# A change to a kernel

A Trainium2 kernel in Tile for eight cores. Each change is traced through the code before it is run; then its result is given, and at the end why.

## The inputs

From the reference program:

~~~python
D_MODEL = 1024
BATCH = 1
SEQ = 256
DEPTH = 2
GRID_W = 64
CTX_LEN = 256
ATTN_HEADS = 4
ATTN_HEAD_DIM = 64
ATTN_V_DIM = 2 * ATTN_HEAD_DIM
ATTN_WIDTH = ATTN_HEADS * ATTN_V_DIM
CONV_WIDTH = D_MODEL // 4
CONV_K = 3
POOL_WIDTH = D_MODEL // 4
POOL_WINDOWS = (2, 4, 8, 16)
POOL_GROUPS = len(POOL_WINDOWS)
POOL_GROUP_DIM = POOL_WIDTH // POOL_GROUPS
MIX_WIDTH = ATTN_WIDTH + CONV_WIDTH + POOL_WIDTH
D_FF = 2816
ROPE_BASE = 10000.0
Q_BLOCK = 128
N_MOD = 9
EPS = 1e-6
COL_SIZES = (ATTN_WIDTH, ATTN_WIDTH, ATTN_WIDTH, CONV_WIDTH, CONV_WIDTH, CONV_WIDTH, POOL_WIDTH)
COL_SPLITS = tuple(int(v) for v in np.cumsum(COL_SIZES)[:-1])
IN_COLS = sum(COL_SIZES)
kernel_name = "hymba_diffattn_conv_pool_macaron_dit"
_drawn_inputs = setup_float32
def setup_float32(seed: int = 0) -> dict:
    key = jax.random.key(0)
    ks = jax.random.split(key, 20)
    def n(k, shape, s):
        return jax.random.normal(k, shape, jnp.float32) * s
    return {
        "x": n(ks[0], (BATCH, SEQ, D_MODEL), 1.0),
        "c": n(ks[1], (BATCH, D_MODEL), 1.0),
        "ctx": n(ks[2], (BATCH, CTX_LEN, D_MODEL), 1.0),
        "c_ctx": n(ks[3], (D_MODEL,), 1.0),
        "norm_w": 1.0 + n(ks[4], (DEPTH, 3, D_MODEL), 0.1),
        "w_mod": n(ks[5], (DEPTH, D_MODEL, N_MOD * D_MODEL), 0.5 * D_MODEL ** -0.5),
        "b_mod": n(ks[6], (DEPTH, N_MOD * D_MODEL), 0.02),
        "ffn1_w_gu": n(ks[7], (DEPTH, D_MODEL, 2 * D_FF), D_MODEL ** -0.5),
        "ffn1_w_down": n(ks[8], (DEPTH, D_FF, D_MODEL), D_FF ** -0.5),
        "ffn2_w_gu": n(ks[9], (DEPTH, D_MODEL, 2 * D_FF), D_MODEL ** -0.5),
        "ffn2_w_down": n(ks[10], (DEPTH, D_FF, D_MODEL), D_FF ** -0.5),
        "w_in": n(ks[11], (DEPTH, D_MODEL, IN_COLS), D_MODEL ** -0.5),
        "w_out": n(ks[12], (DEPTH, MIX_WIDTH, D_MODEL), MIX_WIDTH ** -0.5),
        "q_norm_w": 1.0 + n(ks[13], (DEPTH, ATTN_HEAD_DIM), 0.1),
        "k_norm_w": 1.0 + n(ks[14], (DEPTH, ATTN_HEAD_DIM), 0.1),
        "lambda_qk": n(ks[15], (DEPTH, 4, ATTN_HEAD_DIM), 0.1),
        "subln_w": 1.0 + n(ks[16], (DEPTH, ATTN_V_DIM), 0.1),
        "conv_w": n(ks[17], (DEPTH, CONV_K, CONV_WIDTH), CONV_K ** -0.5),
        "pool_w": n(ks[18], (DEPTH, POOL_GROUPS, POOL_GROUP_DIM, POOL_GROUP_DIM), POOL_GROUP_DIM ** -0.5),
        "pool_scale": 1.0 + n(ks[19], (DEPTH, POOL_WIDTH), 0.1),
    }
def setup_float32(seed=0):
    import zlib
    import numpy as np
    out = dict(_drawn_inputs(seed))
    spreads = {}
    factors = {'q_norm_w': 5.227, 'k_norm_w': 5.438, 'lambda_qk': 8.0, 'pool_scale': 3.214}
    for name, (base, spread) in spreads.items():
        noise = np.random.default_rng([zlib.crc32(name.encode()), seed]).standard_normal(out[name].shape)
        drawn = base * np.exp(spread * noise) if base else spread * noise
        out[name] = __import__('jax').numpy.asarray(drawn.astype(out[name].dtype))
    for name, factor in factors.items():
        out[name] = (out[name] * factor).astype(out[name].dtype)
    return out
def setup_inputs():
    return {k: jnp.asarray(v).astype(jnp.bfloat16) for k, v in setup_float32(0).items()}
~~~

## The kernel

This version passes the check below.

~~~python
import math
import ml_dtypes
import numpy as np
import concourse.bass as bass
from concourse import mybir
F32 = mybir.dt.float32
BF = mybir.dt.bfloat16
ACT = mybir.ActivationFunctionType
ALU = mybir.AluOpType
AX = mybir.AxisListType
MESH = ("core_a", "core_b", "hbm")
EPS = 1e-6
T = 256
SWAP16 = [(i + 16) % 32 for i in range(32)]
def input_shard_spec():
    return {
        "x": (None, None, MESH),
        "ctx": (None, None, MESH),
        "c": (None, MESH),
        "c_ctx": (MESH,),
        "norm_w": (None, None, MESH),
        "w_mod": (None, MESH, None),
        "ffn1_w_down": (None, MESH, None),
        "ffn2_w_down": (None, MESH, None),
        "w_out": (None, None, MESH),
        "conv_w": (None, None, MESH),
    }
def _bf(a):
    return np.ascontiguousarray(a.astype(ml_dtypes.bfloat16))
def _consts():
    ident = np.eye(128, dtype=np.float32)
    blk = np.kron(np.eye(2), np.ones((64, 64)))
    ones = np.ones((128, 128))
    hot = np.zeros((128, 144))
    hot[:72] = np.kron(np.eye(72), np.ones((1, 2))) / 8.0
    cb = _bf(np.concatenate([ident, blk, ones, hot], axis=1))
    inv = 10000.0 ** (-np.arange(16, dtype=np.float32) / 16)
    t = np.arange(T)
    pos = [(t // 64).astype(np.float32), (t % 64).astype(np.float32)]
    cs = np.zeros((128, 2, T), np.float32)
    for p in range(128):
        d = p % 64
        ax, half, j = d // 32, (d % 32) // 16, d % 16
        ang = pos[ax] * inv[j]
        cs[p, 0] = np.cos(ang)
        cs[p, 1] = np.sin(ang) * (-1.0 if half == 0 else 1.0)
    pm = np.zeros((4, T, T), np.float32)
    for g, win in enumerate((2, 4, 8, 16)):
        for q in range(T):
            lo, hi = max(q - win // 2, 0), min(q + win // 2, T)
            pm[g, lo:hi, q] = 1.0 / (hi - lo)
            pm[g, q, q] -= 1.0
    pm = _bf(pm.reshape(4, 2, 128, T).transpose(0, 2, 1, 3).reshape(4 * 128, 2 * T))
    return cb, cs.reshape(128, 2 * T), pm
def kernel(tc, ins, outs):
    nc = tc.nc
    out = outs[0]
    V, S, PE, G, SP = nc.vector, nc.scalar, nc.tensor, nc.gpsimd, nc.sync
    cb_np, cs_np, pm_np = _consts()
    cb_d = nc.inline_tensor(cb_np, name="cst_bf")
    cs_d = nc.inline_tensor(cs_np, name="cst_rope")
    pm_d = nc.inline_tensor(pm_np, name="cst_pool")
    from contextlib import ExitStack
    es = ExitStack()
    with es:
        es.enter_context(nc.allow_non_contiguous_dma(reason="small vectors"))
        wp = es.enter_context(tc.sbuf_pool(name="weights", bufs=1))
        rp = es.enter_context(tc.sbuf_pool(name="recv", bufs=1))
        cp = es.enter_context(tc.sbuf_pool(name="const", bufs=1))
        ap = es.enter_context(tc.sbuf_pool(name="acts", bufs=2))
        pg = es.enter_context(tc.psum_pool(name="pg", bufs=2))
        pd = es.enter_context(tc.psum_pool(name="pd", bufs=2))
        pr = es.enter_context(tc.psum_pool(name="pr", bufs=2))
        pid = SP.partition_id()
        hd = pid // 2
        vhalf = V.partition_id() % 2
        cb = cp.tile([128, 528], BF, name="cb")
        ident, blk, ones, hot = cb[:, 0:128], cb[:, 128:256], cb[:, 256:384], cb[:, 384:528]
        cvec = cp.tile([128, 2], BF, name="cvec")
        S.dma_start(out=cvec[:, 0:1], in_=ins["c"].rearrange("o p -> p o"))
        S.dma_start(out=cvec[:, 1:2], in_=ins["c_ctx"].rearrange("(p o) -> p o", o=1))
        S.dma_start(out=cb[:], in_=cb_d[:, :])
        xin = {}
        for s, nm in (("c", "ctx"), ("x", "x")):
            xin[s] = cp.tile([128, 2, 128], BF, name="xin_" + s)
            S.dma_start(out=xin[s][:], in_=ins[nm][0].rearrange("(t p) d -> p t d", p=128))
        wm = {}
        def load_mod(l, i0, n):
            t = wp.tile([128, n * 1024], BF, name=f"wm{l}{i0}", tag=f"wm{i0}")
            SP.dma_start(out=t[:], in_=ins["w_mod"][l][:, i0 * 1024:(i0 + n) * 1024])
            wm[(l, i0)] = t
        gu, wd, wi, wo, wcp = {}, {}, {}, {}, {}
        def load_gu(l, f):
            src = ins[f"ffn{f}_w_gu"][l].rearrange("(k p) f -> p k f", p=128)
            t = wp.tile([128, 8, 2, 352], BF, name=f"gu{l}{f}", tag="gu1" if f == 1 else f"gu{l}2")
            for k in range(0, 8, 4):
                for h in range(2):
                    SP.dma_start(out=t[:, k:k + 4, h, :], in_=src[:, k:k + 4, bass.ds(pid * 352 + h * 2816, 352)])
            gu[(l, f)] = t
        def load_wd(l, f):
            t = wp.tile([128, 3, 1024], BF, name=f"wd{l}{f}", tag="wd1" if f == 1 else f"wd{l}2")
            src = ins[f"ffn{f}_w_down"][l]
            SP.dma_start(out=t[:, 0:2, :], in_=src[0:256].rearrange("(k p) f -> p k f", p=128))
            SP.dma_start(out=t[0:96, 2, :], in_=src[256:352])
            wd[(l, f)] = t
        def load_wi(l):
            t = wp.tile([128, 8, 512], BF, name=f"wi{l}")
            src = ins["w_in"][l].rearrange("(k p) f -> p k f", p=128)
            for j in range(3):
                SP.dma_start(out=t[:, :, j * 128:(j + 1) * 128], in_=src[:, :, bass.ds(hd * 128 + j * 512, 128)])
            for j in range(4):
                SP.dma_start(out=t[:, :, 384 + j * 32:416 + j * 32], in_=src[:, :, bass.ds(pid * 32 + (1536 + j * 256), 32)])
            wi[l] = t
        def load_wo(l):
            t = wp.tile([128, 4, 128], BF, name=f"wo{l}")
            src = ins["w_out"][l]
            SP.dma_start(out=t[:], in_=src[0:512].rearrange("(k p) f -> p k f", p=128))
            t2 = wp.tile([64, 8, 128], BF, name=f"wcp{l}")
            SP.dma_start(out=t2[0:32], in_=src[512:768].rearrange("(r p) f -> p r f", p=32))
            t3 = wp.tile([128, 2, 128], BF, name=f"wpl{l}")
            SP.dma_start(out=t3[:], in_=src[768:1024].rearrange("(q p) f -> p q f", p=128))
            B = cp.tile([128, 2, 128], BF, name=f"pw{l}")
            V.memset(B[:], 0.0)
            pwv = ins["pool_w"][l].rearrange("(q g) c d -> g c q d", g=2)
            SP.dma_start(out=B[0:64, :, 0:64], in_=pwv[0])
            SP.dma_start(out=B[64:128, :, 64:128], in_=pwv[1])
            wo[l], wcp[l] = t, t2
            return t3, B
        load_mod(0, 0, 3)
        nw = cp.tile([128, 6], BF, name="nw")
        S.dma_start(out=nw[:], in_=ins["norm_w"].rearrange("l j p -> p (l j)"))
        bm = cp.tile([72, 2, 128], BF, name="bm")
        S.dma_start(out=bm[:], in_=ins["b_mod"].rearrange("l (t p) -> t l p", p=128))
        qkw = cp.tile([128, 2, 2], BF, name="qkw")
        for i in range(2):
            S.dma_start(out=qkw[i * 64:(i + 1) * 64, 0, :], in_=ins["q_norm_w"].rearrange("l d -> d l"))
            S.dma_start(out=qkw[i * 64:(i + 1) * 64, 1, :], in_=ins["k_norm_w"].rearrange("l d -> d l"))
        cw = cp.tile([32, 6], BF, name="cw")
        S.dma_start(out=cw[:], in_=ins["conv_w"].rearrange("l k c -> c (l k)"))
        slw = cp.tile([128, 2], BF, name="slw")
        S.dma_start(out=slw[:], in_=ins["subln_w"].rearrange("l e -> e l"))
        psc = cp.tile([128, 2, 2], BF, name="psc")
        S.dma_start(out=psc[:], in_=ins["pool_scale"].rearrange("l (q p) -> p l q", p=128))
        lqk = cp.tile([128, 2, 2, 2, 64], BF, name="lqk")
        S.dma_start(
            out=lqk[:].rearrange("p l a b d -> p (l a b d)"),
            in_=ins["lambda_qk"].rearrange("l j d -> (l j d)").unsqueeze(0).to_broadcast([128, 512]),
        )
        load_gu(0, 1)
        load_wd(0, 1)
        rope = cp.tile([128, 2, T], F32, name="rope")
        SP.dma_start(out=rope[:].rearrange("p a t -> p (a t)"), in_=cs_d[:, :])
        load_mod(0, 3, 6)
        load_wi(0)
        poolm = cp.tile([128, 2, T], BF, name="poolm")
        SP.dma_start(out=poolm[:].rearrange("p a t -> p (a t)"), in_=pm_d[bass.ds(hd * 128, 128), :])
        wo_parts = {0: load_wo(0)}
        load_gu(0, 2)
        load_wd(0, 2)
        load_mod(1, 0, 3)
        load_mod(1, 3, 6)
        load_gu(1, 1)
        load_wd(1, 1)
        load_wi(1)
        wo_parts[1] = load_wo(1)
        load_gu(1, 2)
        load_wd(1, 2)
        shared = []
        def rtile(shape, dt, name):
            t = rp.tile(shape, dt, name=name)
            shared.append(t)
            return t
        rmod = {
            (0, 0): rtile([128, 8, 6], F32, "rm00"),
            (0, 3): rtile([128, 8, 12], F32, "rm03"),
            (1, 0): rtile([128, 8, 6], F32, "rm10"),
            (1, 3): rtile([128, 8, 12], F32, "rm13"),
        }
        ru, rs_, ra2a, ratt, rcp = {}, {}, {}, {}, {}
        for s in "cx":
            for j in range(2):
                ru[(s, j)] = rtile([128, 8, 258], BF, f"ru{s}{j}")
                rs_[(s, j)] = rtile([128, 8, 2], F32, f"rst{s}{j}")
            ru[(s, 2)], rs_[(s, 2)] = ru[(s, 0)], rs_[(s, 0)]
            ra2a[(s, 0)] = ra2a[(s, 1)] = rtile([128, 8, T], BF, f"ra{s}")
            ratt[s] = rtile([128, 8, 128], BF, f"rat{s}")
            rcp[s] = rtile([64, 8, T], BF, f"rcp{s}")
        rfin = rtile([128, 2, 8, 128], BF, "rfin")
        NS = 64
        cc = es.enter_context(
            tc.collective(replica_groups=[list(range(8))], shared_outs=[t[:] for t in shared], sems=NS)
        )
        sem_i = iter(cc.sems)
        def send(dst, src, **pat):
            sm = next(sem_i)
            inc = cc.remote_dma_broadcast_einops(dst, src, remote_sem=sm, **pat)
            cc.wait_inc(sm, inc, acquire=[dst])
        AG = dict(repeat="R p f -> S p R f")
        A2A = dict(rearrange="R p S f -> S p R f")
        sc = cp.tile([128, 2], BF, name="sc")
        S.activation(sc[:], cvec[:], ACT.Silu)
        mod = {}
        def mods(l, i0, n):
            w = wm[(l, i0)]
            ps = pd.tile([128, n, 8, 2], F32, tag="pd", name="ps_mod")
            flat = ps[:].rearrange("p i s b -> p (i s b)")
            PE.matmul(flat, lhsT=bm[:, l, :], rhs=hot[0:72, i0 * 16:(i0 + n) * 16], start=True, stop=False,
                      skip_group_check=True)
            for t in range(n * 8):
                PE.matmul(flat[:, t * 2:t * 2 + 2], lhsT=w[:, t * 128:(t + 1) * 128], rhs=sc[:], start=False,
                          stop=t == n * 8 - 1, skip_group_check=True)
            part = cp.tile([128, 8, n, 2], F32, name=f"mp{l}{i0}")
            V.tensor_copy(part[:], ps[:].rearrange("p i s b -> p s i b"))
            r = rmod[(l, i0)]
            send(r[:], part[:].rearrange("p s i b -> p s (i b)"), **A2A)
            m = cp.tile([128, n, 2], F32, name=f"mod{l}{i0}")
            V.tensor_reduce(m[:].rearrange("p i b -> p (i b)"), r[:].rearrange("p r f -> p f r"), axis=AX.X, op=ALU.add)
            for i in range(n):
                mod[(l, i0 + i)] = m[:, i, :]
        scal = {}
        def mod_scalars(l, j):
            a = cp.tile([128, 2], F32, name=f"a{l}{j}")
            V.tensor_scalar(a[:], mod[(l, 3 * j + 1)], 1.0, nwf[:, l * 3 + j:l * 3 + j + 1], op0=ALU.add, op1=ALU.mult)
            g = mod[(l, 3 * j + 2)]
            if j != 1:
                g2 = cp.tile([128, 2], F32, name=f"g{l}{j}")
                V.tensor_scalar(g2[:], g, 0.5, None, op0=ALU.mult)
                g = g2[:]
            scal[(l, j)] = (a, g)
        col = {"x": 0, "c": 1}
        h = {}
        for s in "cx":
            ps = pr.tile([128, T], BF, tag="pr", name="ps_x")
            for t in range(2):
                PE.transpose(ps[:, t * 128:(t + 1) * 128], xin[s][:, t, :], ident)
            h[s] = ap.tile([128, T], F32, tag="h" + s, name="h")
            V.tensor_copy(h[s][:], ps[:])
        nwf = cp.tile([128, 6], F32, name="nwf")
        V.tensor_copy(nwf[:], nw[:])
        identf = cp.tile([128, 128], F32, name="identf")
        V.tensor_copy(identf[:], ident)
        onesf = cp.tile([128, 128], F32, name="onesf")
        V.memset(onesf[:], 1.0)
        nhalf = cp.tile([128, 4], F32, name="nhalf")
        V.memset(nhalf[:], -0.5)
        def rsqrt(src, n, eps, tag, scale=None):
            y = ap.tile([128, n], F32, tag="rq" + tag, name="rq")
            if scale is None:
                V.tensor_scalar(y[:], src, eps, None, op0=ALU.add)
            else:
                V.tensor_scalar(y[:], src, scale, eps, op0=ALU.mult, op1=ALU.add)
            z = ap.tile([128, n], F32, tag="rz" + tag, name="rz")
            G.tensor_tensor(z[:], y[:], nhalf[:, 0:n], op=ALU.pow)
            return z
        mods(0, 0, 3)
        mod_scalars(0, 0)
        def send_u(l, j, s):
            a, _ = scal[(l, j)]
            b = col[s]
            u = ap.tile([128, 258], BF, tag="u" + s, name="u", bufs=1)
            V.tensor_copy(u[:, 256:257], mod[(l, 3 * j)][:, b:b + 1])
            V.memset(u[:, 257:258], 0.0)
            V.tensor_scalar(u[:, 0:T], h[s][:], a[:, b:b + 1], None, op0=ALU.mult)
            send(ru[(s, j)][:], u[:], **AG)
            sq = ap.tile([128, T], BF, tag="hsq" + s, name="hsq", bufs=1)
            S.activation(sq[:], h[s][:], ACT.Square)
            ps = pr.tile([128, 2], F32, tag="pr", name="ps_st")
            for t in range(2):
                PE.matmul(ps[:, t:t + 1], lhsT=sq[:, t * 128:(t + 1) * 128], rhs=ones[:, 0:1], start=True, stop=True)
            st = ap.tile([128, 2], F32, tag="st" + s, name="st")
            V.tensor_copy(st[:], ps[:])
            send(rs_[(s, j)][:], st[:], **AG)
        def bcast(rc, n, tag):
            ps = pr.tile([128, n * 128], F32, tag="pr", name="ps_r")
            dg = ap.tile([128, n, 128], F32, tag="diag", name="diag", bufs=1)
            for t in range(n):
                V.tensor_scalar(dg[:, t, :], identf[:], rc[:, t:t + 1], None, op0=ALU.mult)
            for t in range(n):
                PE.matmul(ps[:, t * 128:(t + 1) * 128], lhsT=onesf[:], rhs=dg[:, t, :], start=True, stop=True)
            return ps
        def rstd(j, s):
            y = ap.tile([128, 2], F32, tag="rsum", name="rsum")
            V.tensor_reduce(y[:], rs_[(s, j)][:].rearrange("p r t -> p t r"), axis=AX.X, op=ALU.add)
            rc = rsqrt(y[:], 2, EPS, "t", 1.0 / 1024)
            ps = bcast(rc, 2, "r")
            r = ap.tile([128, T], F32, tag="r" + s, name="r")
            V.tensor_copy(r[:], ps[:])
            return r
        FT = [(0, 128), (128, 128), (256, 96)]
        def ffn_gu(l, j, s):
            f = 1 if j == 0 else 2
            u, w = ru[(s, j)], gu[(l, f)]
            hid = ap.tile([128, 3, T], BF, tag="hid" + s, name="hid", bufs=1)
            r = None
            for m, (f0, M) in enumerate(FT):
                ps = pg.tile([128, 2, 512], F32, tag="pg", name="ps_gu")
                for q in range(2):
                    for k in range(8):
                        PE.matmul(ps[:M, q, 0:257], lhsT=w[:, k, q, f0:f0 + M], rhs=u[:, k, 0:257], start=k == 0, stop=k == 7)
                if r is None:
                    r = rstd(j, s)
                b = ap.tile([128, 2], F32, tag="gub", name="gub")
                V.tensor_copy(b[:M], ps[:M, :, 256:257].rearrange("p q o -> p (q o)"))
                t = ap.tile([128, 2, T], F32, tag="gut", name="gut")
                V.tensor_tensor(t[:M], ps[:M, :, 0:T], r[:M].unsqueeze(1).to_broadcast([M, 2, T]), op=ALU.mult)
                sg = ap.tile([128, T], F32, tag="gus", name="gus")
                S.activation(sg[:M], t[:M, 0, :], ACT.Silu, bias=b[:M, 0:1])
                V.scalar_tensor_tensor(hid[:M, m, :], t[:M, 1, :], b[:M, 1:2], sg[:M], op0=ALU.add, op1=ALU.mult)
            return hid
        def ffn_down(l, j, s, hid):
            f = 1 if j == 0 else 2
            w = wd[(l, f)]
            part = ap.tile([128, 8, T], BF, tag="part" + s, name="part", bufs=1)
            for jj in range(4):
                ps = pd.tile([128, 2, T], F32, tag="pd", name="ps_d")
                for q in range(2):
                    d0 = (jj * 2 + q) * 128
                    for m, (f0, M) in enumerate(FT):
                        PE.matmul(ps[:, q, :], lhsT=w[:M, m, d0:d0 + 128], rhs=hid[:M, m, :], start=m == 0, stop=m == 2)
                if jj % 2 == 0:
                    S.copy(part[:, 2 * jj:2 * jj + 2, :], ps[:])
                else:
                    V.tensor_copy(part[:, 2 * jj:2 * jj + 2, :], ps[:])
            send(ra2a[(s, 0 if j == 0 else 1)][:], part[:], **A2A)
        def add_h(l, j, s, ps):
            g = scal[(l, j)][1]
            b = col[s]
            hn = ap.tile([128, T], F32, tag="h" + s, name="h")
            V.scalar_tensor_tensor(hn[:], ps, g[:, b:b + 1], h[s][:], op0=ALU.mult, op1=ALU.add)
            h[s] = hn
        def ffn_fin(l, j, s):
            r = ra2a[(s, 0 if j == 0 else 1)]
            ps = pr.tile([128, T], F32, tag="pr", name="ps_red")
            for k in range(8):
                PE.matmul(ps[:], lhsT=ident, rhs=r[:, k, :], start=k == 0, stop=k == 7)
            add_h(l, j, s, ps[:])
        qkwf = cp.tile([128, 2, 2], F32, name="qkwf")
        cwf = cp.tile([32, 6], F32, name="cwf")
        slf = cp.tile([128, 2], F32, name="slf")
        pscf = cp.tile([128, 2, 2], F32, name="pscf")
        nlam = cp.tile([128, 2], F32, name="nlam")
        ropeq = cp.tile([128, 2, 128], F32, name="ropeq")
        def mixer_consts():
            V.tensor_copy(qkwf[:], qkw[:])
            V.tensor_copy(cwf[:], cw[:])
            V.tensor_copy(pscf[:], psc[:])
            for l in range(2):
                li = 0.8 - 0.6 * math.exp(-0.3 * l)
                V.tensor_scalar(slf[:, l:l + 1], slw[:, l:l + 1], (1.0 - li) * math.sqrt(128.0), None, op0=ALU.mult)
            V.tensor_copy(ropeq[:], rope[:, :, bass.ds(vhalf * 128, 128)])
            pl = cp.tile([128, 4, 64], F32, name="lprod")
            lv = lqk[:].rearrange("p l a b d -> p (l a) b d")
            V.tensor_tensor(pl[:], lv[:, :, 0, :], lv[:, :, 1, :], op=ALU.mult)
            ls = cp.tile([128, 2, 2], F32, name="lsum")
            V.tensor_reduce(ls[:].rearrange("p l a -> p (l a)"), pl[:], axis=AX.X, op=ALU.add)
            le = cp.tile([128, 2, 2], F32, name="lexp")
            S.activation(le[:], ls[:], ACT.Exp)
            for l in range(2):
                li = 0.8 - 0.6 * math.exp(-0.3 * l)
                V.scalar_tensor_tensor(nlam[:, l:l + 1], le[:, l, 1:2], -li, le[:, l, 0:1], op0=ALU.add, op1=ALU.subtract)
        def pool_weights(l):
            t3, B = wo_parts[l]
            for q in range(2):
                V.tensor_scalar(t3[:, q, :], t3[:, q, :], pscf[:, l, q:q + 1], None, op0=ALU.mult)
            psb = pr.tile([128, 2, 128], BF, tag="pr", name="ps_B")
            for q in range(2):
                PE.transpose(psb[:, q, :], B[:, q, :], ident)
            Bt = cp.tile([128, 2, 128], BF, name=f"pwt{l}")
            V.tensor_copy(Bt[:], psb[:])
            for q in range(2):
                ps = pr.tile([64, 4, 128], F32, tag="pr", name="ps_W2")
                for k in range(4):
                    PE.matmul(ps[32:64, k, :], lhsT=Bt[:, q, k * 32:(k + 1) * 32], rhs=t3[:, q, :], start=True, stop=True)
                V.tensor_copy(wcp[l][32:64, 4 * q:4 * q + 4, :], ps[32:64])
        kv = {}
        def proj_tile(l, s, j, M=128):
            u, w = ru[(s, 1)], wi[l]
            ps = pd.tile([128, 512], F32, tag="pd", name="ps_p")
            for k in range(8):
                PE.matmul(ps[:, 0:257], lhsT=w[:, k, j * 128:(j + 1) * 128], rhs=u[:, k, 0:257], start=k == 0, stop=k == 7)
            b = ap.tile([128, 1], F32, tag="pb", name="pb", bufs=4)
            V.tensor_copy(b[:], ps[:, 256:257])
            return ps, b
        def qk_norm(l, s, which, ps, b, r, n, sl):
            tg = "qk"[which]
            t = ap.tile([128, n], F32, tag=tg + "t", name="qkt", bufs=1)
            V.tensor_tensor(t[:], ps[:, sl], r[:, sl], op=ALU.mult)
            sq = ap.tile([128, n], BF, tag=tg + "sq", name="qksq", bufs=1)
            S.activation(sq[:], t[:], ACT.Square, bias=b[:])
            k2 = ap.tile([128, n], F32, tag=tg + "2", name="qk2", bufs=1)
            V.tensor_scalar(k2[:], t[:], b[:], qkwf[:, which, l:l + 1], op0=ALU.add, op1=ALU.mult)
            nt = n // 128
            pss = pr.tile([128, nt, 2], F32, tag="pr", name="ps_ss")
            for q in range(nt):
                PE.matmul(pss[:, q, :], lhsT=sq[:, q * 128:(q + 1) * 128], rhs=blk[:, 0:128:64], start=True, stop=True)
            rs = rsqrt(pss[:].rearrange("p q i -> p (q i)"), nt * 2, 64 * EPS, tg)
            hat = ap.tile([128, n], BF, tag=tg + "hat" + s, name="qkhat", bufs=1)
            if s == "x":
                tb = rope if which else ropeq
                pt = ap.tile([128, n], F32, tag=tg + "pt", name="qkpt", bufs=1)
                V.stream_shuffle(pt[:], k2[:], SWAP16)
                V.tensor_tensor(k2[:], k2[:], tb[:, 0, :], op=ALU.mult)
                V.tensor_tensor(pt[:], pt[:], tb[:, 1, :], op=ALU.mult)
                V.tensor_tensor(k2[:], k2[:], pt[:], op=ALU.add)
            if which == 0:
                V.tensor_copy(hat[:], k2[:])
                return hat, rs
            psb = pr.tile([128, nt, 128], F32, tag="pr", name="ps_kb")
            rsb = ap.tile([128, nt * 2, 64], F32, tag="rsb", name="rsb", bufs=1)
            V.tensor_copy(rsb[:], rs[:].unsqueeze(2).to_broadcast([128, nt * 2, 64]))
            for q in range(nt):
                PE.matmul(psb[:, q, :], lhsT=rsb[:, q * 2:q * 2 + 2, :].rearrange("p i d -> p (i d)"), rhs=identf[:],
                          start=True, stop=True)
            V.tensor_tensor(hat[:], k2[:], psb[:].rearrange("p q t -> p (q t)"), op=ALU.mult)
            return hat
        def proj(l, s, full):
            r = rstd(1, s)
            ps, b = proj_tile(l, s, 1)
            khat = qk_norm(l, s, 1, ps, b, r, T, slice(0, T))
            ps, b = proj_tile(l, s, 2)
            t = ap.tile([128, T], F32, tag="vt", name="vt", bufs=1)
            V.tensor_tensor(t[:], ps[:, 0:T], r[:], op=ALU.mult)
            vb = ap.tile([128, T], BF, tag="vb", name="vb", bufs=1)
            S.activation(vb[:], t[:], ACT.Identity, bias=b[:])
            pst = pr.tile([128, 2, 128], BF, tag="pr", name="ps_vt")
            for q in range(2):
                PE.transpose(pst[:, q, :], vb[:, q * 128:(q + 1) * 128], ident)
            vtok = ap.tile([128, 2, 128], BF, tag="vtok" + s, name="vtok", bufs=1)
            V.tensor_copy(vtok[:], pst[:])
            qhat = None
            if full:
                ps, b = proj_tile(l, s, 0)
                qhat = qk_norm(l, s, 0, ps, b, r, 128, bass.ds(vhalf * 128, 128))
            kv[s] = (qhat, khat, vtok)
            return r
        def convpool(l, s, r):
            ps, b = proj_tile(l, s, 3)
            t = ap.tile([128, T], F32, tag="cvt", name="cvt", bufs=1)
            V.tensor_tensor(t[:], ps[:, 0:T], r[:], op=ALU.mult)
            cf = ap.tile([128, T], BF, tag="cf", name="cf", bufs=1)
            S.activation(cf[:], t[:], ACT.Identity, bias=b[:])
            c3 = ap.tile([32, 2, T], F32, tag="c3", name="c3", bufs=1)
            S.activation(c3[:, 0, :], t[32:64], ACT.Identity, bias=b[32:64])
            S.activation(c3[:, 1, :], t[64:96], ACT.Identity, bias=b[64:96])
            up = ap.tile([32, T + 2], F32, tag="up", name="up", bufs=1)
            V.memset(up[:, 0:1], 0.0)
            V.memset(up[:, T + 1:T + 2], 0.0)
            V.tensor_tensor(up[:, 1:T + 1], c3[:, 0, :], c3[:, 1, :], op=ALU.mult)
            y = ap.tile([32, T], F32, tag="cy", name="cy", bufs=1)
            V.tensor_scalar(y[:], up[:, 0:T], cwf[:, l * 3:l * 3 + 1], None, op0=ALU.mult)
            for k in (1, 2):
                V.scalar_tensor_tensor(y[:], up[:, k:k + T], cwf[:, l * 3 + k:l * 3 + k + 1], y[:], op0=ALU.mult, op1=ALU.add)
            msg = ap.tile([64, T], BF, tag="cmsg" + s, name="cmsg", bufs=1)
            V.scalar_tensor_tensor(msg[0:32], t[0:32], b[0:32], y[:], op0=ALU.add, op1=ALU.mult)
            pst = pr.tile([128, 2, 128], BF, tag="pr", name="ps_pt")
            for q in range(2):
                PE.transpose(pst[:, q, :], cf[:, q * 128:(q + 1) * 128], ident)
            pt = ap.tile([128, 2, 32], BF, tag="ptok", name="ptok", bufs=1)
            V.tensor_copy(pt[:], pst[:, :, 96:128])
            psp = pr.tile([64, T], F32, tag="pr", name="ps_pl")
            for q in range(2):
                PE.matmul(psp[32:64, :], lhsT=pt[:, q, :], rhs=poolm[:, q, :], start=q == 0, stop=q == 1)
            S.copy(msg[32:64], psp[32:64])
            send(rcp[s][:], msg[:], **AG)
        def attn(l, s):
            (qh, rq), _, _ = kv[s]
            keys = ["x", "c"] if s == "x" else ["c"]
            n = T * len(keys)
            ps = pg.tile([128, 2, 512], F32, tag="pg", name="ps_s")
            for i in range(2):
                rows = slice(i * 64, (i + 1) * 64)
                for e, kk in enumerate(keys):
                    PE.matmul(ps[:, i, e * T:(e + 1) * T], lhsT=qh[rows, :], rhs=kv[kk][1][rows, :], start=True, stop=True)
            mx = ap.tile([128, 2], F32, tag="mx", name="mx")
            V.tensor_reduce(mx[:], ps[:, :, 0:n], axis=AX.X, op=ALU.max)
            q8 = ap.tile([128, 2], F32, tag="q8", name="q8")
            V.tensor_scalar(q8[:], rq[:], 8.0, None, op0=ALU.mult)
            V.scalar_tensor_tensor(mx[:], mx[:], -1.0, q8[:], op0=ALU.mult, op1=ALU.mult)
            p = ap.tile([128, 2, n], BF, tag="p" + s, name="p", bufs=1)
            sm = ap.tile([128, 2], F32, tag="sm", name="sm")
            for i in range(2):
                S.activation(p[:, i, :], ps[:, i, 0:n], ACT.Exp, bias=mx[:, i:i + 1], scale=q8[:, i:i + 1], accum_out=sm[:, i:i + 1])
            rc = ap.tile([128, 2], F32, tag="rc", name="rc")
            V.reciprocal(rc[:], sm[:])
            V.tensor_tensor(rc[:, 1:2], rc[:, 1:2], nlam[:, l:l + 1], op=ALU.mult)
            V.tensor_scalar(p[:, 1, :], p[:, 1, :], rc[:, 1:2], None, op0=ALU.mult)
            a = ap.tile([128, n], BF, tag="a" + s, name="a", bufs=1)
            V.scalar_tensor_tensor(a[:], p[:, 0, :], rc[:, 0:1], p[:, 1, :], op0=ALU.mult, op1=ALU.add)
            nt = n // 128
            pst = pr.tile([128, nt, 128], BF, tag="pr", name="ps_at")
            for q in range(nt):
                PE.transpose(pst[:, q, :], a[:, q * 128:(q + 1) * 128], ident)
            at = ap.tile([128, nt, 128], BF, tag="at" + s, name="at", bufs=1)
            V.tensor_copy(at[:], pst[:])
            po = pr.tile([128, 128], F32, tag="pr", name="ps_o")
            for q in range(nt):
                PE.matmul(po[:], lhsT=at[:, q, :], rhs=kv[keys[q // 2]][2][:, q % 2, :], start=q == 0, stop=q == nt - 1)
            sq = ap.tile([128, 128], F32, tag="osq", name="osq", bufs=1)
            so = ap.tile([128, 1], F32, tag="oss", name="oss")
            S.activation(sq[:], po[:], ACT.Square, accum_out=so[:])
            rs = rsqrt(so[:], 1, 128 * EPS, "o")
            ob = ap.tile([128, 128], BF, tag="ob", name="ob")
            V.tensor_scalar(ob[:], po[:], rs[:], None, op0=ALU.mult)
            pst = pr.tile([128, 128], BF, tag="pr", name="ps_ot")
            PE.transpose(pst[:], ob[:], ident)
            msg = ap.tile([128, 128], BF, tag="amsg" + s, name="amsg", bufs=1)
            V.tensor_scalar(msg[:], pst[:], slf[:, l:l + 1], None, op0=ALU.mult)
            send(ratt[s][:], msg[:], **AG)
        def outproj(l, s):
            ps = pr.tile([128, T], F32, tag="pr", name="ps_op")
            for k in range(8):
                PE.matmul(ps[:], lhsT=wcp[l][:, k, :], rhs=rcp[s][:, k, :], start=k == 0, stop=False)
            ra = ratt[s][:].rearrange("p (k two) t -> p k (two t)", two=2)
            for k in range(4):
                PE.matmul(ps[:], lhsT=wo[l][:, k, :], rhs=ra[:, k, :], start=False, stop=k == 3)
            add_h(l, 1, s, ps[:])
        hid = {}
        send_u(0, 0, "c")
        send_u(0, 0, "x")
        mods(0, 3, 6)
        mixer_consts()
        pool_weights(0)
        pool_weights(1)
        for l in range(2):
            if l == 1:
                pass
            hid["c"] = ffn_gu(l, 0, "c")
            ffn_down(l, 0, "c", hid["c"])
            hid["x"] = ffn_gu(l, 0, "x")
            if l == 0:
                mod_scalars(0, 1)
                mod_scalars(0, 2)
            ffn_fin(l, 0, "c")
            send_u(l, 1, "c")
            ffn_down(l, 0, "x", hid["x"])
            rc = proj(l, "c", l == 0)
            ffn_fin(l, 0, "x")
            send_u(l, 1, "x")
            if l == 0:
                convpool(l, "c", rc)
                attn(l, "c")
            rx = proj(l, "x", True)
            convpool(l, "x", rx)
            attn(l, "x")
            if l == 0:
                mods(1, 0, 3)
                mods(1, 3, 6)
                for j in range(3):
                    mod_scalars(1, j)
                outproj(l, "c")
                send_u(l, 2, "c")
            outproj(l, "x")
            send_u(l, 2, "x")
            if l == 0:
                hid["c"] = ffn_gu(l, 2, "c")
                ffn_down(l, 2, "c", hid["c"])
                hid["x"] = ffn_gu(l, 2, "x")
                ffn_fin(l, 2, "c")
                send_u(1, 0, "c")
                ffn_down(l, 2, "x", hid["x"])
                ffn_fin(l, 2, "x")
                send_u(1, 0, "x")
            else:
                hid["x"] = ffn_gu(l, 2, "x")
                ffn_down(l, 2, "x", hid["x"])
                ffn_fin(l, 2, "x")
        hb = ap.tile([128, T], BF, tag="hb", name="hb", bufs=1)
        V.tensor_copy(hb[:], h["x"][:])
        ps = pr.tile([128, 2, 128], BF, tag="pr", name="ps_f")
        for t in range(2):
            PE.transpose(ps[:, t, :], hb[:, t * 128:(t + 1) * 128], ident)
        fo = ap.tile([128, 2, 128], BF, tag="fo", name="fo", bufs=1)
        V.tensor_copy(fo[:], ps[:])
        for t in range(2):
            send(rfin[:, t], fo[:, t, :], **AG)
            SP.dma_start(out=out[0, t * 128:(t + 1) * 128, :].rearrange("p (r d) -> p r d", r=8), in_=rfin[:, t])
~~~

## The check

Each version is built for the chip and then run in the instruction-level simulator with its race detector on. The run must end, and the outputs must be finite and agree with the reference within bounds. A version can fail by a data race, a semaphore race, a deadlock, NaN or inf, wrong values, a read of memory that it has not written, or a refusal by the build. The simulator fills memory that was never written with NaN and refuses most reads of bytes that still belong to an earlier tile. Tile gives a tile its slot at its first write; tiles of one tag take their slots in the order in which the code first writes them, while other ready work may be reordered; a deadlock over slots is found when the kernel is built.

## Change 1, to the kernel above

~~~diff
--- before.py
+++ after.py
@@ -5,6 +5,7 @@
 from concourse import mybir
 F32 = mybir.dt.float32
 BF = mybir.dt.bfloat16
+I32 = mybir.dt.int32
 ACT = mybir.ActivationFunctionType
 ALU = mybir.AluOpType
 AX = mybir.AxisListType
@@ -85,9 +86,23 @@
             xin[s] = cp.tile([128, 2, 128], BF, name="xin_" + s)
             S.dma_start(out=xin[s][:], in_=ins[nm][0].rearrange("(t p) d -> p t d", p=128))
         wm = {}
+        wq = []
+        DEPTH_DMA = 2
+        def wload(out, in_):
+            d = SP.dma_start(out=out, in_=in_)
+            if len(wq) >= DEPTH_DMA:
+                tc.add_manual_dep(
+                    d.ins, wq[-DEPTH_DMA].ins.name,
+                    mybir.DependencyInfo(mybir.DependencyClass.Sync, mybir.DependencyReason.DATA),
+                    reason="bound the weight loads in flight",
+                )
+            wq.append(d)
+            return d
         def load_mod(l, i0, n):
             t = wp.tile([128, n * 1024], BF, name=f"wm{l}{i0}", tag=f"wm{i0}")
-            SP.dma_start(out=t[:], in_=ins["w_mod"][l][:, i0 * 1024:(i0 + n) * 1024])
+            for i in range(0, n, 2):
+                e = min(i + 2, n)
+                wload(t[:, i * 1024:e * 1024], ins["w_mod"][l][:, (i0 + i) * 1024:(i0 + e) * 1024])
             wm[(l, i0)] = t
         gu, wd, wi, wo, wcp = {}, {}, {}, {}, {}
         def load_gu(l, f):
@@ -95,52 +110,52 @@
             t = wp.tile([128, 8, 2, 352], BF, name=f"gu{l}{f}", tag="gu1" if f == 1 else f"gu{l}2")
             for k in range(0, 8, 4):
                 for h in range(2):
-                    SP.dma_start(out=t[:, k:k + 4, h, :], in_=src[:, k:k + 4, bass.ds(pid * 352 + h * 2816, 352)])
+                    wload(t[:, k:k + 4, h, :], src[:, k:k + 4, bass.ds(pid * 352 + h * 2816, 352)])
             gu[(l, f)] = t
         def load_wd(l, f):
             t = wp.tile([128, 3, 1024], BF, name=f"wd{l}{f}", tag="wd1" if f == 1 else f"wd{l}2")
             src = ins[f"ffn{f}_w_down"][l]
-            SP.dma_start(out=t[:, 0:2, :], in_=src[0:256].rearrange("(k p) f -> p k f", p=128))
-            SP.dma_start(out=t[0:96, 2, :], in_=src[256:352])
+            wload(t[:, 0:2, :], src[0:256].rearrange("(k p) f -> p k f", p=128))
+            wload(t[0:96, 2, :], src[256:352])
             wd[(l, f)] = t
         def load_wi(l):
             t = wp.tile([128, 8, 512], BF, name=f"wi{l}")
             src = ins["w_in"][l].rearrange("(k p) f -> p k f", p=128)
             for j in range(3):
-                SP.dma_start(out=t[:, :, j * 128:(j + 1) * 128], in_=src[:, :, bass.ds(hd * 128 + j * 512, 128)])
+                wload(t[:, :, j * 128:(j + 1) * 128], src[:, :, bass.ds(hd * 128 + j * 512, 128)])
             for j in range(4):
-                SP.dma_start(out=t[:, :, 384 + j * 32:416 + j * 32], in_=src[:, :, bass.ds(pid * 32 + (1536 + j * 256), 32)])
+                wload(t[:, :, 384 + j * 32:416 + j * 32], src[:, :, bass.ds(pid * 32 + (1536 + j * 256), 32)])
             wi[l] = t
         def load_wo(l):
             t = wp.tile([128, 4, 128], BF, name=f"wo{l}")
             src = ins["w_out"][l]
-            SP.dma_start(out=t[:], in_=src[0:512].rearrange("(k p) f -> p k f", p=128))
+            wload(t[:], src[0:512].rearrange("(k p) f -> p k f", p=128))
             t2 = wp.tile([64, 8, 128], BF, name=f"wcp{l}")
-            SP.dma_start(out=t2[0:32], in_=src[512:768].rearrange("(r p) f -> p r f", p=32))
+            wload(t2[0:32], src[512:768].rearrange("(r p) f -> p r f", p=32))
             t3 = wp.tile([128, 2, 128], BF, name=f"wpl{l}")
-            SP.dma_start(out=t3[:], in_=src[768:1024].rearrange("(q p) f -> p q f", p=128))
+            wload(t3[:], src[768:1024].rearrange("(q p) f -> p q f", p=128))
             B = cp.tile([128, 2, 128], BF, name=f"pw{l}")
             V.memset(B[:], 0.0)
             pwv = ins["pool_w"][l].rearrange("(q g) c d -> g c q d", g=2)
-            SP.dma_start(out=B[0:64, :, 0:64], in_=pwv[0])
-            SP.dma_start(out=B[64:128, :, 64:128], in_=pwv[1])
+            wload(B[0:64, :, 0:64], pwv[0])
+            wload(B[64:128, :, 64:128], pwv[1])
             wo[l], wcp[l] = t, t2
             return t3, B
         load_mod(0, 0, 3)
         nw = cp.tile([128, 6], BF, name="nw")
-        S.dma_start(out=nw[:], in_=ins["norm_w"].rearrange("l j p -> p (l j)"))
+        S.dma_start(nw[:], ins["norm_w"].rearrange("l j p -> p (l j)"))
         bm = cp.tile([72, 2, 128], BF, name="bm")
-        S.dma_start(out=bm[:], in_=ins["b_mod"].rearrange("l (t p) -> t l p", p=128))
+        S.dma_start(bm[:], ins["b_mod"].rearrange("l (t p) -> t l p", p=128))
         qkw = cp.tile([128, 2, 2], BF, name="qkw")
         for i in range(2):
-            S.dma_start(out=qkw[i * 64:(i + 1) * 64, 0, :], in_=ins["q_norm_w"].rearrange("l d -> d l"))
-            S.dma_start(out=qkw[i * 64:(i + 1) * 64, 1, :], in_=ins["k_norm_w"].rearrange("l d -> d l"))
+            S.dma_start(qkw[i * 64:(i + 1) * 64, 0, :], ins["q_norm_w"].rearrange("l d -> d l"))
+            S.dma_start(qkw[i * 64:(i + 1) * 64, 1, :], ins["k_norm_w"].rearrange("l d -> d l"))
         cw = cp.tile([32, 6], BF, name="cw")
-        S.dma_start(out=cw[:], in_=ins["conv_w"].rearrange("l k c -> c (l k)"))
+        S.dma_start(cw[:], ins["conv_w"].rearrange("l k c -> c (l k)"))
         slw = cp.tile([128, 2], BF, name="slw")
-        S.dma_start(out=slw[:], in_=ins["subln_w"].rearrange("l e -> e l"))
+        S.dma_start(slw[:], ins["subln_w"].rearrange("l e -> e l"))
         psc = cp.tile([128, 2, 2], BF, name="psc")
-        S.dma_start(out=psc[:], in_=ins["pool_scale"].rearrange("l (q p) -> p l q", p=128))
+        S.dma_start(psc[:], ins["pool_scale"].rearrange("l (q p) -> p l q", p=128))
         lqk = cp.tile([128, 2, 2, 2, 64], BF, name="lqk")
         S.dma_start(
             out=lqk[:].rearrange("p l a b d -> p (l a b d)"),
@@ -149,11 +164,11 @@
         load_gu(0, 1)
         load_wd(0, 1)
         rope = cp.tile([128, 2, T], F32, name="rope")
-        SP.dma_start(out=rope[:].rearrange("p a t -> p (a t)"), in_=cs_d[:, :])
+        wload(rope[:].rearrange("p a t -> p (a t)"), cs_d[:, :])
         load_mod(0, 3, 6)
         load_wi(0)
         poolm = cp.tile([128, 2, T], BF, name="poolm")
-        SP.dma_start(out=poolm[:].rearrange("p a t -> p (a t)"), in_=pm_d[bass.ds(hd * 128, 128), :])
+        wload(poolm[:].rearrange("p a t -> p (a t)"), pm_d[bass.ds(hd * 128, 128), :])
         wo_parts = {0: load_wo(0)}
         load_gu(0, 2)
         load_wd(0, 2)
@@ -241,8 +256,6 @@
         V.tensor_copy(identf[:], ident)
         onesf = cp.tile([128, 128], F32, name="onesf")
         V.memset(onesf[:], 1.0)
-        nhalf = cp.tile([128, 4], F32, name="nhalf")
-        V.memset(nhalf[:], -0.5)
         def rsqrt(src, n, eps, tag, scale=None):
             y = ap.tile([128, n], F32, tag="rq" + tag, name="rq")
             if scale is None:
@@ -250,7 +263,14 @@
             else:
                 V.tensor_scalar(y[:], src, scale, eps, op0=ALU.mult, op1=ALU.add)
             z = ap.tile([128, n], F32, tag="rz" + tag, name="rz")
-            G.tensor_tensor(z[:], y[:], nhalf[:, 0:n], op=ALU.pow)
+            q = ap.tile([128, n], F32, tag="rn" + tag, name="rn")
+            zi = z[:].bitcast(I32)
+            V.tensor_scalar(zi, y[:].bitcast(I32), 1, -1, op0=ALU.logical_shift_right, op1=ALU.bitwise_xor)
+            V.tensor_scalar_add_int(zi, zi, 0x5F3759DF + 1)
+            for _ in range(3):
+                V.tensor_tensor(q[:], z[:], z[:], op=ALU.mult)
+                V.scalar_tensor_tensor(q[:], q[:], -0.5, y[:], op0=ALU.mult, op1=ALU.mult)
+                V.scalar_tensor_tensor(z[:], q[:], 1.5, z[:], op0=ALU.add, op1=ALU.mult)
             return z
         mods(0, 0, 3)
         mod_scalars(0, 0)
~~~

### Trace

1. The diff, in order.
- `I32` is added as a dtype name.
- `wload` keeps a list `wq` and, from the third load on, adds a Sync dependency on `wq[-DEPTH_DMA]`, with `DEPTH_DMA = 2`.
- `load_mod` is cut into pieces of two 1024-column blocks (tags `wm0`, `wm3`).
- `load_gu`, `load_wd`, `load_wi`, `load_wo`, `rope` and `poolm` go through `wload` (tags `gu1`, `gu02`, `gu12`, `wd1`, `wd02`, `wd12`, and single-use tiles).
- Seven small-vector loads on `S` pass out and in by position.
- `nhalf` is removed.
- `rsqrt` replaces the GpSimd `pow` by a bit-pattern seed and three Newton steps on `V`, with a new tag `"rn" + tag`.

2. `load_mod` pieces. For n = 3, `range(0, 3, 2)` gives i = 0 (columns 0:2048) and i = 2 with e = 3 (2048:3072). For n = 6 it gives 0, 2, 4, ending at 6144. The source runs `(i0 + i) * 1024` to `(i0 + e) * 1024`, so i0 = 3 covers 3072:9216. The whole tile is written once and all matmul reads fall inside it. This closes.

3. `S.dma_start(nw[:], ...)` by position: the order out, in matches the form `dma_start(out, in)`. The values are unchanged. This closes.

4. `rsqrt` arithmetic. With a = bits(y) >> 1, xor with -1 gives -a - 1; adding `0x5F3759DF + 1` gives magic - a, the standard seed. If the add runs through the fp32 ALU, the Trainium skill's VectorE page says integers are exact only below 2^24; a result near 2^30 is then rounded by some tens of units in the last place, and the operands likewise. That is a relative seed error near 1e-5, well below the seed's own error of about 3.4%. The steps compute q = z·z, q = -0.5·q·y, z = (q + 1.5)·z. The error goes 3.4e-2, then about 1.7e-3, 4.5e-6, and fp32 rounding. Values close.

5. `rsqrt` operands. `y` is written in SBUF before its bitcast is read; `z` is first written through `zi`, the same bytes. The PSUM source `pss` is read only by the first `tensor_scalar`, as one tensor input. `q` is written by `z*z` before it is read. Inputs all start at partition 0, so both SBUF inputs share a quadrant. The definition of `tensor_scalar_add_int` is not printed; its legality is left open and cannot be a finding. `nhalf` has no other reader, so its removal leaves no dangling name.

6. SBUF growth: the `rn` tiles are at most 4 fp32 columns, so a space sum is not needed.

7. The load chain. The entries of `wq` by index, in the order of the calls:
- `load_mod(0,0,3)` 0–1, `load_gu(0,1)` 2–5, `load_wd(0,1)` 6–7, `rope` 8, `load_mod(0,3,6)` 9–11
- `load_wi(0)` 12–18, `poolm` 19, `load_wo(0)` 20–24, `load_gu(0,2)` 25–28, `load_wd(0,2)` 29–30
- `load_mod(1,0,3)` 31–32, `load_mod(1,3,6)` 33–35, `load_gu(1,1)` 36–39, `load_wd(1,1)` 40–41
- `load_wi(1)` 42–48, `load_wo(1)` 49–53, `load_gu(1,2)` 54–57, `load_wd(1,2)` 58–59.

At the append of load n, `len(wq)` is n and `wq[-2]` is load n-2. Load 0 and load 1 get no edge; load 2 waits for 0; load 30 for 28; load 59 for 57. Two chains arise, even and odd, each in strict order.

8. Does a chain pass through a load that waits for a slot? The pool `weights` has `bufs=1`. `gu01` and `gu11` share the tag `gu1`, so load 36, the first write of `gu11`, needs the release of `gu01`, and load 37 writes the same tile. `gu01` is released after its last reader, the matmuls of `ffn_gu(0, 0, "x")`. Likewise `wd11` (40, 41) needs the last `ffn_down(0, 0, "x")` matmul. `wm10` and `wm13` need only `mods(0,0,3)` and `mods(0,3,6)`, whose loads are 0–1 and 9–11; these close.

9. What lies behind loads 36 and 37? The two loads of `B` for layer 1, `wload(B[0:64, :, 0:64], pwv[0])` and `wload(B[64:128, :, 64:128], pwv[1])`, are 52 and 53. Even: 52, 50, 48, 46, 44, 42, 40, 38, 36. Odd: 53, 51, 49, 47, 45, 43, 41, 39, 37. Neither can start before `gu01` is released.

10. Does anything before `ffn_gu(0, 0, "x")` need `B` of layer 1? The code calls `pool_weights(1)` before the loop over `l`. It writes `psb = pr.tile(..., tag="pr", name="ps_B")` with `PE.transpose(psb[:, q, :], B[:, q, :], ident)`, which reads `B` after loads 52 and 53. Its `ps_W2` tiles also read `t3`, load 51. All have tag `pr`.

11. Can `ffn_gu(0, 0, ...)` run without those `pr` tiles? For stream c, tile m = 0 fills a `pg` slot with 32 or fewer banks of concern aside: `[128, 2, 512]` F32, one of two slots. Then `r = rstd(j, s)` calls `bcast`, which allocates `ps_r` with tag `pr`, later in code than `ps_B` of layer 1. Tiles of one tag are first written in code order, so `ps_r` may not be first written before `ps_B`(1) and both `ps_W2`. Without `r`, `V.tensor_tensor(t[:M], ps[:M, :, 0:T], r...)` cannot run, so the `pg` slots of m = 0 and m = 1 stay held and the matmuls of m = 2 have no slot. `ffn_gu(0, 0, "x")` comes after in `pg` order.

12. Correction to step 11: the phrase on banks there is beside the point; the only fact used is that `pg` has `bufs=2` and three tiles per stream.

13. The cycle: `ps_B`(1) needs loads 52 and 53; these need 36 and 37; these need `gu01` released; that needs `ffn_gu(0, 0, "c")` and `"x"` finished; these need `ps_r`; that follows `ps_B`(1) in tag `pr`. Could it be open before the change as well? Then loads of `wo_parts[1]` had their own unshared tiles and no edge to `gu11`, so as ready work they could be taken ahead of the slot-blocked load. The new edges at `wq[-DEPTH_DMA]` remove that freedom. The cycle does not close itself elsewhere.

14. Weighing. The cycle holds on every schedule, since each link is a data dependency, one of the new Sync dependencies of `wload`, a slot or the tag order. The unprinted integer-add helper is the only other uncertainty. The forecast is a deadlock over slots, found at the build: `load_gu(1, 1)` waits for `gu1` while `ps_B` of layer 1 waits behind it.

Verdict before the run: it deadlocks (chance of passing: 7 in 100).

### Result

The version deadlocked.

~~~text
concourse.bass_interp.DeadlockException: Deadlock detected!
Tile up_1140 (needed by I-1141, InstMemset from kernel.py::466) is waiting for a slot of tag 'up' (without tag= or offset=, a tile's tag is its name) of pool 'acts' (bufs=1); all of that tag's slots are held by up_916.
Tile ps_gu_525 (needed by I-526, InstMatmult from kernel.py::319) is waiting for a slot of tag 'pg' of pool 'pg' (bufs=2); all of that tag's slots are held by ps_gu_452, ps_gu_501.
Tile gu11_197 (needed by I-198, InstDMACopy from kernel.py::92) is waiting for a slot of tag 'gu1' of pool 'weights' (bufs=1); all of that tag's slots are held by gu01_148.
Tile diag_620 (needed by I-621, InstTensorScalarPtr from kernel.py::297) is waiting for a slot of tag 'diag' (without tag= or offset=, a tile's tag is its name) of pool 'acts' (bufs=1); all of that tag's slots are held by diag_487.
Tile u_1332 (needed by I-1333, InstTensorCopy from kernel.py::281) is waiting for a slot of tag 'uc' of pool 'acts' (bufs=1); all of that tag's slots are held by u_699.
Tile u_1362 (needed by I-1363, InstTensorCopy from kernel.py::281) is waiting for a slot of tag 'ux' of pool 'acts' (bufs=1); all of that tag's slots are held by u_883.
If the tiles on a line above must be live at the same time, raise bufs= for their tag or give some of them another tag.
Core 0, ins I-199, InstDMACopy from kernel.py::92 deadlocked waiting for instruction I-198, InstDMACopy from kernel.py::92 to start in instruction I-199
Core 0, ins I-200, InstDMACopy from kernel.py::92 deadlocked waiting for instruction I-198, InstDMACopy from kernel.py::92 to complete in instruction I-200
Core 0, ins I-207, InstDMACopy from kernel.py::92 deadlocked waiting for instruction I-204, InstDMACopy from kernels/tile_own_96072
~~~

## Trying a fix

Step 13 found this fault: `gu11_197` waits for `gu01_148`, and `ps_gu_525` for `ps_gu_452` and `ps_gu_501`. The repair takes loads 36 to 41 out from ahead of `load_wo(1)`; issuing them after it keeps the two-load bound whole.

~~~diff
--- before.py
+++ after.py
@@ -175,8 +175,8 @@
         load_mod(1, 0, 3)
         load_mod(1, 3, 6)
+        load_wi(1)
+        wo_parts[1] = load_wo(1)
         load_gu(1, 1)
         load_wd(1, 1)
-        load_wi(1)
-        wo_parts[1] = load_wo(1)
         load_gu(1, 2)
         load_wd(1, 2)
~~~

`load_wi(1)` becomes loads 36 to 42 and `load_wo(1)` 43 to 47. Behind them in the chain, only `wm10` and `wm13` wait for slots, released by `mods`, which precedes `pool_weights`. `gu11` and `wd11` become 48 to 53; only layer 1 needs what follows them. Tile sizes and tag order stay. The remaining risk is that the deadlock hid a wrong value in the integer seed of `rsqrt`, whose helper is not printed; passing is likely. Chance of passing: 88 in 100.

The patched version passed the check.

The pass confirms that the reordered loads cure the fault for the check, and that no wrong value lay behind it; the patched version was not run on a chip. Nothing of the change is given up: only the call order of the layer 1 loads differs. "Behind them in the chain, only `wm10` and `wm13` wait for slots" is false read as later loads: these are 31 to 35, ahead, while `gu11` and `wd11` follow and also wait.

## Why change 1 failed

The deciding rule is Tile's, given with the check: tiles of one tag are first written in code order, so a `pr` tile of the first `rstd` cannot overtake those of `pool_weights(1)`. Before the change no edge bound the loads of `load_wo(1)` to those of `gu11`, so they could be taken early while `gu11` waited for its slot.

On a chip. The build stops while the instructions are being ordered, so no program exists and nothing reaches a chip.

The trace in hindsight. The forecast was right. Steps 7 to 13 decided it, and the load numbers in them hold when recounted. Step 11's loose words on banks are withdrawn in step 12. Step 5 left the unprinted `tensor_scalar_add_int` open. The failure does not test it, but the patched version keeps that line, so the build and the simulator accept it.

To carry over. When new dependencies chain loads in call order, check whether a load that waits for a slot now stands ahead of one that an earlier-written tile of a shared tag needs, and follow that tag's order back to the slot's release.
